# A change to a kernel

A Trainium2 kernel in raw Bass. Each change is traced through the code before it is run; then its result is given, and at the end why.

## The inputs

From the reference program:

~~~python
D_MODEL = 1024
BATCH = 1
SEQ = 512
DEPTH = 2
N_EVEN = (DEPTH + 1) // 2
N_ODD = DEPTH // 2
RMS_EPS = 1e-6
ROPE_THETA = 10000.0
Q_BLOCK = 128
GRID_W = 64
D_FF = 2816
A_HEADS = 4
A_DH = 64
A_QK = A_HEADS * 2 * A_DH
A_V = A_HEADS * 2 * A_DH
B_HEADS = 8
B_DH = 64
B_W = B_HEADS * B_DH
NA_ROWS = 8
NA_COLS = 16
C_WIDTH = 512
C_BLOCKS = 8
C_BW = C_WIDTH // C_BLOCKS
CONV_W = 4
RG_C = 8.0
D_HEADS = 8
D_NOPE = 64
D_ROPE = 32
D_VDIM = 64
D_Q_RANK = 256
D_KV_RANK = 128
EVEN_IN = 2 * A_QK + A_V + 3 * B_W
EVEN_MIX = A_V + B_W
ODD_IN = 2 * C_WIDTH + D_Q_RANK + D_KV_RANK + D_ROPE
ODD_MIX = C_WIDTH + D_HEADS * D_VDIM
kernel_name = "hybrid_diff_na_rglru_mla_encoder"
~~~

The reference program's inputs, by name, type and shape:

~~~text
x: float32 [1, 512, 1024]
ffn1_norm: float32 [2, 1024]
ffn1_wg: float32 [2, 1024, 2816]
ffn1_wu: float32 [2, 1024, 2816]
ffn1_wd: float32 [2, 2816, 1024]
mix_norm: float32 [2, 1024]
ffn2_norm: float32 [2, 1024]
ffn2_wg: float32 [2, 1024, 2816]
ffn2_wu: float32 [2, 1024, 2816]
ffn2_wd: float32 [2, 2816, 1024]
final_norm: float32 [1024]
ev_w_in: float32 [1, 1024, 3072]
ev_w_out: float32 [1, 1024, 1024]
diff_lam: float32 [1, 4, 64]
diff_subln: float32 [1, 128]
na_rpb: float32 [1, 8, 15, 31]
od_w_in: float32 [1, 1024, 1440]
od_w_out: float32 [1, 1024, 1024]
conv_w: float32 [1, 4, 512]
conv_b: float32 [1, 512]
rg_wa: float32 [1, 2, 8, 64, 64]
rg_ba: float32 [1, 2, 512]
rg_wx: float32 [1, 2, 8, 64, 64]
rg_bx: float32 [1, 2, 512]
rg_lam: float32 [1, 2, 512]
mla_gq: float32 [1, 256]
mla_gkv: float32 [1, 128]
mla_wuq: float32 [1, 256, 768]
mla_wukv: float32 [1, 128, 1024]
~~~

## The kernel

This version passes the check below. Parts that the changes do not touch are left out, as marked.

~~~python
from contextlib import ExitStack
import numpy as np
import concourse.bass as bass
from concourse import mybir
ACT = mybir.ActivationFunctionType
ALU = mybir.AluOpType
AX = mybir.AxisListType.X
F32 = mybir.dt.float32
F32R = mybir.dt.float32r
P = 128
SEQ, D, FF = 512, 1024, 2816
KD = D // P
TT = SEQ // P
NF = FF // P
PAIRS = NF // 2
# ... lines 16 to 29 left out
NS = 3
WARM = 14
RP = PAIRS - NS
# ... lines 33 to 39 left out
def build_trunk(nc, xT, units, gains, consts, colvec, lamvec, rpb, ident_d, perm_d, rope_a, rope_d, masks_d, last_gain, out):
    ctx = ExitStack()
    with ctx:
        def sem(name):
            return ctx.enter_context(nc.semaphore(name))
# ... lines 45 to 77 left out
        mc = sb("mc", [P, 2, 3, HALF], F32, ffn_mem)
# ... lines 79 to 196 left out
        ones_set = sem("ones_set")
        raw_in = [sem("raw_in0"), sem("raw_in1")]
        w_hi = sem("w_hi")
        w_lo = sem("w_lo")
        w_hi_part = sem("w_hi_part")
        w_lo_part = sem("w_lo_part")
        w_half = sem("w_half")
        w_front_hi = sem("w_front_hi")
        w_front_lo = sem("w_front_lo")
        x_new = sem("x_new")
        xg_hi = sem("xg_hi")
        xg_lo = sem("xg_lo")
        sq_done = sem("sq_done")
        sq_sum = sem("sq_sum")
        ssum_done = sem("ssum_done")
        std_done = sem("std_done")
        rstd = sem("rstd")
        tg_done = sem("tg_done")
        silu_done = sem("silu_done")
        s2_done = sem("s2_done")
        xn_done = sem("xn_done")
        xg_free = sem("xg_free")
        s_sum = sem("s_sum")
        s_hi = sem("s_hi")
        s_lo = sem("s_lo")
# ... lines 222 to 227 stand in the diff
        y_done = sem("y_done")
        xt_done = sem("xt_done")
        xt_read = sem("xt_read")
        fnorm = sem("fnorm")
        out_v = sem("out_v")
        out_a = sem("out_a")
        stored = sem("stored")
        setup = sem("setup")
        even_in = sem("even_in")
        def split_hi(act, c, p=0, n=UNIT):
            act.wait_ge(raw_in[c % 2], 16 * p + 16 * (c // 2 + 1))
            if c >= 2:
                act.wait_ge(w_half, 4 * p + 2 * (c - 1))
            nc.scalar.activation(wh[:, c % 2, 0:n], raw[:, c % 2, 0:n], ACT.Copy).then_inc(w_hi, 1)
        def split_lo(dve, c, p=0, n=UNIT):
            dve.wait_ge(w_hi, 2 * p + c + 1)
            nc.vector.tensor_tensor(wl[:, c % 2, 0:n], raw[:, c % 2, 0:n], wh[:, c % 2, 0:n].bitcast(F32),
                                    ALU.subtract).then_inc(w_lo, 1)
        def strip(buf, q):
            return buf.rearrange("p (m c) -> p m c", m=2)[:, :, q * 256:(q + 1) * 256]
        def start_act(act):
            act.wait_ge(ones_set, 1)
            nc.scalar.activation(mc[:, 0, 0, 0:1], ones[:, 0:1], ACT.Copy)
            act.wait_ge(gain_in, 16)
            for q in range(4):
# ... lines 253 to 264 left out
        def start_dve(dve):
# ... lines 266 to 275 left out
            for n, h in enumerate((4, 2, 1)):
# ... lines 277 to 281 left out
                nc.vector.tensor_tensor(dst, xn[:, 0:h, :], xn[:, h:2 * h, :], ALU.add).then_inc(sq_sum, 1 if h > 1 else 5)
# ... lines 283 to 332 left out
        def finish_dve(dve, n, scale, last_unit, held=KD, split=None, b0=0):
            for b in range(b0, KD):
# ... lines 335 to 340 left out
                nc.vector.scalar_tensor_tensor(x[:, b, :], ps[:, b, :], scale, x[:, b, :],
                                               ALU.mult, ALU.add).then_inc(x_new, 1)
# ... lines 343 to 349 left out
            nc.vector.scalar_tensor_tensor(xgl[:, b, :], x[:, b, :], gain[:, n * KD + b:n * KD + b + 1],
                                           xgh[:, b, :].bitcast(F32), ALU.mult, ALU.subtract).then_inc(xg_lo, 1)
        def finish_act(act, n, last_unit=None, held=KD, split=None, blocks=range(KD)):
            for b in blocks:
                if b == KD // 2 and split is not None:
                    split_hi(act, split)
                if n:
                    act.wait_ge(x_new, 8 * (n - 1) + b + 1)
                else:
                    act.wait_ge(x_in[b // 2], 16)
                if n < 6 and b < held:
                    if b >= 6 and last_unit is not None:
                        act.wait_ge(w_half, 2 * (last_unit + 1))
                    nc.scalar.activation(xgh[:, b, :], x[:, b, :], ACT.Copy,
                                         scale=gain[:, n * KD + b:n * KD + b + 1]).then_inc(xg_hi, 1)
                if b == 0 and n:
                    act.wait_ge(ssum_done, n)
                if b == 1 and n:
                    act.wait_ge(sq_sum, 7 * n)
                if b >= 3:
                    act.wait_ge(sq_sum, 7 * n + b - 2)
                dst = acc[:, :] if b == 0 else sqt[:, b % 2, :]
                nc.scalar.activation(dst, x[:, b, :], ACT.Square).then_inc(sq_done, 1)
            for b in range(held, KD):
# ... lines 374 to 381 stand in the diff
                nc.gpsimd.tensor_tensor(acc[:, :], acc[:, :], sqt[:, b % 2, :], ALU.add).then_inc(sq_sum, 1)
        def norm_pe(pe, n, bank):
            pe.wait_ge(sq_sum, 7 * (n + 1))
            nc.tensor.matmul(ps[:, bank, :], ones[:, :], acc[:, :], start=True, stop=True).then_inc(ssum_done, 1)
        def norm_act(act, n, bank):
            act.wait_ge(ssum_done, n + 1)
            if n:
                act.wait_ge(rstd, n)
            nc.scalar.activation(std, ps[:, bank, :], ACT.Sqrt, bias=col(C_EPS),
                                 scale=1.0 / D).then_inc(std_done, 1)
        def norm_dve(dve, n):
            dve.wait_ge(std_done, n + 1)
            nc.vector.reciprocal(rB[:, :], std).then_inc(rstd, 1)
        def gate_bank(p):
            return 5 if p == 1 else 0
        def ffn_up_pe(pe, f, B, n, p):
            c0, c1 = B + 2 * p, B + 2 * p + 1
            if c0:
                pe.wait_ge(w_lo, c0 + 1)
            if p == 0:
                block_T2(pe, (ps[:, 0, :], ps[:, 1, :]), c0, 8 * n, P, 1024)
                if n:
                    norm_pe(pe, n, 4)
            else:
# ... lines 406 to 420 left out
            q = j % 7
            half = B % 2 if q < 4 else 1 - B % 2
            return buf[:, half, (q % 4) * 512:(q % 4 + 1) * 512]
        def operand(B, j):
            x_, a, _ = STEPS[j]
            return ws[:, a, :] if a < A11 else raw[:, (B + x_) % 2, (a - A11) * 512:(a - A11 + 1) * 512]
        def right(b, k):
            if b < B11:
                return tmh[:, b, k, :], tml[:, b, k, :]
            i = (B11, B21, B22).index(b)
            h, l = right_tiles(i)
            return h[:, k, :], l[:, k, :]
        def right_tiles(i):
            if i:
                return (b21h[:, :, :], b21l[:, :, :]) if i == 1 else (b22h[:, :, :], b22l[:, :, :])
            return tuple(m[:, :, :].rearrange("p k s -> p (k s)")[:, 48:48 + 4 * HALF].rearrange("p (k n) -> p k n", k=4)
                         for m in (xgh, xgl))
        def left_count(f, r, j):
            return (38 + 12 * RP) * f + 7 + 12 * r + j + 1 - (j >= 7)
        def prod_wait(eng, f, B, r, j):
            if j in (10, 13):
                eng.wait_ge(w_half, 2 * (B + 2 * NS + 2 * r) + (2 if j == 10 else 4))
            else:
                eng.wait_ge(s_prod, (24 + 12 * RP) * f + 12 * r + j + 1 - (j > 10))
# ... lines 445 to 451 stand in the diff
                pe.wait_ge(s_lo, (38 + 12 * RP) * f + 11)
            else:
                pe.wait_ge(s_lo, left_count(f, r, j))
            if a == A11 and not first:
                pe.wait_ge(s_comb, combs - 4)
            if first and j == 0:
                pe.wait_ge(tg_done, 2 * NS * (f + 1))
            if first and j == 3:
                pe.wait_ge(a32_done, 22 * f + 2 * NS)
            if a == S2:
                pe.wait_ge(s_copy, copies + 1)
            if a == S1:
                pe.wait_ge(s_copy, copies + 2)
            if a == A22:
                pe.wait_ge(s_comb, combs + 2)
            bank = 4 * x_ + {A11: 0, S2: 0, S1: 0, A12: 1, S3: 2, A22: 2, S4: 3}[a]
            lh, ll = slot(wh, B, j), slot(wl, B, j)
            for k in range(4):
                mm = three(ps[:, bank, 0:HALF], lh[:, k * P:(k + 1) * P], ll[:, k * P:(k + 1) * P], *right(b, k),
                           k == 0 and a in (A11, A12, S3, S4), k == 3, a in (S2, S1, A22))
            mm.then_inc(*((w_half, 2) if j in (10, 13) else (s_prod, 1)))
        def prods_pe(pe, f, B, r):
            for j in range(N_STEP):
                prod_pe(pe, f, B, r, j)
        def left_hi(act, f, B, r, j):
# ... lines 477 to 485 left out
            if a < A11:
                act.wait_ge(s_sum, (24 + 8 * RP) * f + 4 + 8 * r + 4 * x_ + a + 1)
# ... lines 488 to 493 left out
            first = isinstance(r, int) and r == 0
            if a == A22:
                dve.wait_ge(w_hi, B + 2 * NS + 2 * r + x_ + 1)
            else:
                dve.wait_ge(s_hi, left_count(f, r, j) - (1 if first and j < 4 else 0))
            ins = nc.vector.tensor_tensor(slot(wl, B, j), operand(B, j), slot(wh, B, j).bitcast(F32), ALU.subtract)
            ins.then_inc(w_lo if a == A22 else s_lo, 1)
        def left_sum(dve, f, B, r, x_, i):
            first = isinstance(r, int) and r == 0
            c = B + 2 * NS + x_
            q = [raw[:, c % 2, n * 512:(n + 1) * 512] for n in range(4)]
            u, v, op = ((q[2], q[3], ALU.add), (ws[:, S1, :], q[0], ALU.subtract),
                        (q[0], q[2], ALU.subtract), (q[1], ws[:, S2, :], ALU.subtract))[i]
            if i == 0:
                dve.wait_ge(raw_in[c % 2], 16 * r + 16 * (c // 2 + 1))
            if x_:
                dve.wait_ge(s_lo, left_count(f, r, (4, 2, 3, 5)[i]) - (1 if first and i in (1, 2) else 0))
            elif not first:
                dve.wait_ge(s_lo, left_count(f, r - 1, (10, 8, 11, 12)[i]))
            if i in (1, 3):
                dve.wait_ge(s_sum, (24 + 8 * RP) * f + 4 + 8 * r + 4 * x_ + i)
            nc.vector.tensor_tensor(ws[:, i, :], u, v, op).then_inc(s_sum, 1)
        def copy_act(act, f, B, r, j):
            x_, a, _ = STEPS[j]
            prod_wait(act, f, B, r, j)
# ... lines 519 to 525 stand in the diff
            j = ((1, 4, 5, 7), (9, 11, 12, 13))[x_][i]
            m, cols = ((0, slice(0, HALF)), (1, slice(HALF, SEQ)), (0, slice(HALF, SEQ)), (1, slice(0, HALF)))[i]
            bank, part = ((1, 0), (2, 2), (3, 2), (2, 1))[i]
            prod_wait(dve, f, B, r, j)
            dve.wait_ge(s_copy, (12 + 6 * RP) * f + 6 * r + 3 * x_ + (1, 3, 3, 3)[i])
            if x_ == 0:
                if i == 0:
                    dve.wait_ge(silu_done, 22 * f + 2 * NS + 2 * r)
                dst = tg[:, m, cols]
            else:
# ... lines 536 to 542 stand in the diff
        def prods_act(act, f, B, r, r_next, c_down=None):
            for j in range(N_STEP):
                if j in (0, 2, 4, 6, 8, 10):
                    copy_act(act, f, B, r, j)
                if j == 10 and r_next is None:
                    back_hi(act, c_down)
                if j == 6:
                    silu_act(act, f, r, 0)
                if j == 8:
                    silu_act(act, f, r, 1)
                    if r_next is None:
                        two_hi(act, f, c_down, 0)
                if j == 9 and r_next is None:
                    prod_wait(act, f, B, r, 8)
                    front_hi(act, c_down)
                if j + 6 < N_STEP:
                    left_hi(act, f, B, r, j + 6)
                elif r_next is not None:
                    left_hi(act, f, B, r_next, j + 6 - N_STEP)
        def prods_dve(dve, f, B, r, r_next, c_down=None):
            for j in range(N_STEP):
                i = {1: (0, 0), 4: (0, 1), 5: (0, 2), 7: (0, 3), 9: (1, 0), 11: (1, 1), 12: (1, 2), 13: (1, 3)}.get(j)
                if i is not None:
                    comb_dve(dve, f, B, r, *i)
                if j >= 12:
# ... lines 568 to 582 left out
        def right_sums(dve, f):
            b = [xn[:, 4 * (i // 2):4 * (i // 2) + 4, HALF * (i % 2):HALF * (i % 2 + 1)] for i in range(4)]
            done = (24 + 8 * RP) * f
# ... lines 586 to 594 left out
        def sums_hi(act, f, t):
            act.wait_ge(s_sum, (24 + 8 * RP) * f + (1, 3, 3, 4)[t])
            nc.scalar.activation(tmh[:, t], tm32[:, t], ACT.Copy).then_inc(s_hi, 1)
        def sums_lo(dve, f, t):
            dve.wait_ge(s_hi, (38 + 12 * RP) * f + t + 1)
# ... lines 600 to 603 left out
            h, _, x32 = right_part(i)
            nc.scalar.activation(h, x32, ACT.Copy).then_inc(s_hi, 1)
        def right_lo(dve, f, i):
            dve.wait_ge(s_hi, (38 + 12 * RP) * f + (11, 5, 6)[i])
            h, l, x32 = right_part(i)
            nc.vector.tensor_tensor(l, x32, h.bitcast(F32), ALU.subtract).then_inc(s_lo, 1)
        def a_part(i, k2):
            return (ash[:, k2, :], asl[:, k2, :]) if i % 2 == 0 else (tah[:, k2, :], tal[:, k2, :])
        def a_tile(i, k2, j=0):
            return a32[:, bass.ds(2 * i + 4 * j + k2, 1), :]
        def a_hi_act(act, f, i, j=0):
            for k2 in range(2):
                act.wait_ge(a32_done, 22 * f + 2 * i + 4 * j + k2 + 1)
                if i == 0 and k2 == 0 and isinstance(j, int):
                    act.wait_ge(s_lo, left_count(f, RP - 1, 12))
                nc.scalar.activation(a_part(i, k2)[0], a_tile(i, k2, j), ACT.Copy).then_inc(a_hi, 1)
        def a_lo_dve(dve, f, i, j=0):
            for k2 in range(2):
                dve.wait_ge(a_hi, 26 * f + 2 * i + 4 * j + k2 + 1)
                h, l = a_part(i, k2)
                nc.vector.tensor_tensor(l, a_tile(i, k2, j), h.bitcast(F32), ALU.subtract).then_inc(a_lo, 1)
        def down_pe(pe, f, c, i, j=0):
            s = c % 2
            pe.wait_ge(w_lo, 2 * j + c + 1)
            pe.wait_ge(a_lo, 26 * f + 2 * i + 4 * j + 2)
# ... lines 629 to 635 stand in the diff
                mm.then_inc(w_half, 1)
        def down_last_pe(pe, c, src):
            s = c % 2
            pe.wait_ge(w_lo, c + 1)
            for b in range(KD):
                for k2 in range(2):
                    o = k2 * D + b * P
                    mm = three(ps[:, b, :], wh[:, s, o:o + P], wl[:, s, o:o + P], *src(k2), False, k2 == 1)
                if b < KD - 1:
                    mm.then_inc(y_done, 1)
                else:
                    mm.then_inc(w_half, 2)
        def two_place(f, p):
            return p if f < 3 or p < 6 else p + 1 if p < 12 else 13
        def d_base_sum(f):
            return (24 + 8 * RP) * f + 4 + 8 * RP
        def d_base_lo(f):
            return (38 + 12 * RP) * f + 7 + 12 * RP
        def d_base_prod(f):
            return (24 + 12 * RP) * f + 12 * RP
# ... lines 656 to 662 stand in the diff
            return buf[:, c % 2, UNIT // 2:UNIT]
        def front_hi(act, c):
            act.wait_ge(raw_in[c % 2], 16 * (c // 2 + 1))
            nc.scalar.activation(front(wh, c), front(raw, c), ACT.Copy).then_inc(w_front_hi, 1)
        def back_hi(act, c):
            act.wait_ge(w_half, 2 * (c - 1))
            nc.scalar.activation(back(wh, c), back(raw, c), ACT.Copy).then_inc(w_hi, 1)
        def front_lo(dve, c, n):
            dve.wait_ge(w_front_hi, n)
            nc.vector.tensor_tensor(front(wl, c), front(raw, c), front(wh, c).bitcast(F32),
                                    ALU.subtract).then_inc(w_front_lo, 1)
        def back_lo(dve, c, n):
            dve.wait_ge(w_hi, c + 1)
            dve.wait_ge(w_front_lo, n)
            nc.vector.tensor_tensor(back(wl, c), back(raw, c), back(wh, c).bitcast(F32), ALU.subtract).then_inc(w_lo, 1)
        def two_tile(f, p):
            p = two_place(f, p)
            return 20 if p == 13 else 8 + 2 * p if p < 7 else 8 + 2 * (p - 7)
        def two_part(f, p, k2):
            p = two_place(f, p)
            if p == 13:
                return ash[:, k2, :], asl[:, k2, :]
            if p < 7:
                k = (6 if p % 2 == 0 else 2) + k2
                return xgh[:, k, :], xgl[:, k, :]
# ... lines 688 to 712 left out
        def half_unit_pe(pe, f, c, i, p0, k, b0, first, last):
            s = (c + i) % 2
            for p in (p0, p0 + 1):
                pe.wait_ge(a_lo, 26 * f + 2 * p + 2)
                for k2 in range(2):
                    for b in range(4):
                        o = ((p - p0) * 2 + k2) * 512 + b * P
                        mm = three(ps[:, b0 + b, :], wh[:, s, o:o + P], wl[:, s, o:o + P], *two_part(f, p, k2),
                                   first and p == p0 and k2 == 0, last and p > p0 and k2 == 1)
                mm.then_inc(w_half, 1)
        def phases_pe(pe, f, c, n):
            pe.wait_ge(s_comb, d_base_comb(f) - 4)
            for i in range(3):
                pe.wait_ge(w_lo, c + i + 1)
                half_unit_pe(pe, f, c, i, 2 * i, 4, 0, i == 0, f == 3 and i == 2)
            pe.wait_ge(s_comb, d_base_comb(f))
            for j in range(N_STEP):
                d_prod_pe(pe, f, c + 3, 0, j)
            if f == 3:
                last_phase_pe(pe, c)
                return
            pe.wait_ge(w_lo, c + 6)
            pe.wait_ge(a_lo, 26 * f + 14)
            s = (c + 5) % 2
# ... lines 737 to 743 stand in the diff
                               b >= 4 and k2 == 0, b < 4 and k2 == 1)
                if b < 4:
                    mm.then_inc(y_done, 1)
                elif b in (4, 7):
                    mm.then_inc(w_half, 1)
            for i, p0 in ((6, 7), (7, 9)):
                pe.wait_ge(w_lo, c + i + 1)
                half_unit_pe(pe, f, c, i, p0, 4, 4, False, False)
            pe.wait_ge(x_new, 8 * n + 4)
            for j in range(N_STEP):
                d_prod_pe(pe, f, c + 8, 1, j)
            pe.wait_ge(w_lo, c + 11)
            pe.wait_ge(a_lo, 26 * (f + 1))
            s = (c + 10) % 2
            for b in range(4):
                for k in range(4):
                    o = k * 512 + b * P
                    mm = three(ps[:, 4 + b, :], wh[:, s, o:o + P], wl[:, s, o:o + P], *two_part(f, 11 + k // 2, k % 2),
                               False, k == 3)
# ... lines 763 to 779 stand in the diff
            if i:
                return right_tiles(i)
            return tuple(m[:, 4:6, :].rearrange("p k s -> p (k s)").rearrange("p (k n) -> p k n", k=4)
                         for m in (xgh, xgl))
        def d_right(b, k):
            if b < B11:
                return tmh[:, b, k, :], tml[:, b, k, :]
            h, l = d_right_tiles((B11, B21, B22).index(b))
            return h[:, k, :], l[:, k, :]
        def d_quad(i):
            return a32[:, 4 * (i // 2):4 * (i // 2) + 4, HALF * (i % 2):HALF * (i % 2 + 1)]
        T_PLACE = (0, 3, 1, 2)
        def d_quad_hi(act, f, c, i):
            if i == 0:
                act.wait_ge(a32_done, 22 * f + 8)
                act.wait_ge(w_half, 2 * c)
            nc.scalar.activation(d_right_tiles(i)[0], d_quad((0, 2, 3)[i]), ACT.Copy).then_inc(s_hi, 1)
        def d_quad_lo(dve, f, i):
            dve.wait_ge(s_hi, d_base_lo(f) + i + 1)
            h, l = d_right_tiles(i)
            nc.vector.tensor_tensor(l, d_quad((0, 2, 3)[i]), h.bitcast(F32), ALU.subtract).then_inc(s_lo, 1)
        def d_right_sum(dve, f, i):
            b = [d_quad(q) for q in range(4)]
            dst, u, v = ((b[0], b[1], b[0]), (b[1], b[3], b[1]), (b[3], b[3], b[0]), (b[2], b[2], b[3]))[i]
# ... lines 804 to 829 left out
        def d_prod_pe(pe, f, S, h, j):
            x_, a, b = STEPS[j]
            copies = d_base_copy(f) + 6 * h + 3 * x_
# ... lines 833 to 836 left out
            if a == S2:
                pe.wait_ge(s_copy, copies + 1)
            if a == S1:
                pe.wait_ge(s_copy, copies + 2)
# ... lines 841 to 860 left out
            x_, a, _ = STEPS[j]
            if a == A22:
                dve.wait_ge(w_hi, S + x_ + 1)
            else:
                dve.wait_ge(s_hi, d_left_count(f, h, j))
            ins = nc.vector.tensor_tensor(slot(wl, S, j), operand(S, j), slot(wh, S, j).bitcast(F32), ALU.subtract)
            ins.then_inc(w_lo if a == A22 else s_lo, 1)
        def d_left_sum(dve, f, S, h, x_, i):
            c = S + x_
            q = [raw[:, c % 2, n * 512:(n + 1) * 512] for n in range(4)]
            u, v, op = ((q[2], q[3], ALU.add), (ws[:, S1, :], q[0], ALU.subtract),
                        (q[0], q[2], ALU.subtract), (q[1], ws[:, S2, :], ALU.subtract))[i]
            if i == 0:
                dve.wait_ge(raw_in[c % 2], 16 * (c // 2 + 1))
            if x_:
                dve.wait_ge(s_lo, d_left_count(f, h, (4, 2, 3, 5)[i]))
            elif h:
                dve.wait_ge(s_lo, d_left_count(f, 0, (10, 8, 11, 12)[i]))
            else:
                dve.wait_ge(w_half, 2 * (S - 1))
            if i in (1, 3):
                dve.wait_ge(s_sum, d_base_sum(f) + 4 + 8 * h + 4 * x_ + i)
            nc.vector.tensor_tensor(ws[:, i, :], u, v, op).then_inc(s_sum, 1)
        def d_copy_act(act, f, S, h, j):
# ... lines 885 to 891 stand in the diff
            d_prod_wait(dve, f, S, h, 11 if x_ else 3)
            b = 4 * h + 2 * x_ + 1
            for half in range(2):
# ... lines 895 to 908 stand in the diff
            d_quad_hi(act, f, c, 0)
            d_quad_hi(act, f, c, 1)
            two_hi(act, f, c, 2)
            d_quad_hi(act, f, c, 2)
            two_hi(act, f, c, 3)
            d_sums_hi(act, f, 0)
            d_sums_hi(act, f, 1)
            split_hi(act, c + 2)
            two_hi(act, f, c, 4)
            d_sums_hi(act, f, 2)
            d_sums_hi(act, f, 3)
            two_hi(act, f, c, 5)
            for j in range(6):
                d_left_hi(act, f, c + 3, 0, j)
            d_pair_act(act, f, c, 0, c + 3, c + 5, (6,))
            if f == 3:
                last_phase_act(act, c)
                return
            two_hi(act, f, c, 7)
            two_hi(act, f, c, 8)
            split_hi(act, c + 6)
            finish_act(act, n + 1, blocks=range(0, 4))
            split_hi(act, c + 7)
            two_hi(act, f, c, 9)
# ... lines 933 to 938 left out
                d_left_hi(act, f, c + 8, 1, j)
            d_pair_act(act, f, c, 1, c + 8, c + 10, (11, 12))
            split_hi(act, c + PAIRS)
            finish_act(act, n + 1, blocks=range(4, KD))
        def d_pair_act(act, f, c, h, S, c_next, p_next):
            for j in range(N_STEP):
                if j in (0, 2, 4, 6, 8, 10):
                    d_copy_act(act, f, S, h, j)
                if j in (5, 8) and j // 8 < len(p_next):
                    two_hi(act, f, c, p_next[j // 8])
                if j == 9:
                    d_prod_wait(act, f, S, h, 8)
                    front_hi(act, c_next)
                if j == 10:
                    back_hi(act, c_next)
                if j + 6 < N_STEP:
                    d_left_hi(act, f, S, h, j + 6)
        def last_phase_act(act, c):
            two_hi(act, 3, c, 7)
            split_hi(act, c + 6)
            two_hi(act, 3, c, 8)
            two_hi(act, 3, c, 9)
            for j in range(6):
                d_left_hi(act, 3, c + 7, 1, j)
# ... lines 963 to 974 stand in the diff
            for i in range(4):
                d_left_sum(dve, 3, c + 7, 1, 0, i)
            two_lo(dve, 3, 8)
            two_lo(dve, 3, 9)
            for j in range(5):
                d_left_lo(dve, 3, c + 7, 1, j)
# ... lines 981 to 987 stand in the diff
            split_lo(dve, c + 1)
            d_quad_lo(dve, f, 0)
            d_quad_lo(dve, f, 1)
            two_lo(dve, f, 2)
            d_quad_lo(dve, f, 2)
            for i in range(2):
                d_right_sum(dve, f, i)
            two_lo(dve, f, 3)
            for i in range(2, 4):
                d_right_sum(dve, f, i)
            split_lo(dve, c + 2)
            two_lo(dve, f, 4)
            for i in range(2):
                d_sums_lo(dve, f, i)
            for i in range(4):
                d_left_sum(dve, f, c + 3, 0, 0, i)
            two_lo(dve, f, 5)
            for i in range(2, 4):
                d_sums_lo(dve, f, i)
            for j in range(5):
                d_left_lo(dve, f, c + 3, 0, j)
            d_pair_dve(dve, f, 0, c + 3, c + 5, (6,))
            if f == 3:
                last_phase_dve(dve, c)
                return
# ... lines 1013 to 1019 stand in the diff
                                               ALU.mult, ALU.add).then_inc(x_new, 1)
            for b in range(4):
                lo_x(dve, n + 1, b)
            split_lo(dve, c + 7)
            for i in range(4):
                d_left_sum(dve, f, c + 8, 1, 0, i)
            two_lo(dve, f, 9)
            two_lo(dve, f, 10)
            for j in range(4):
                d_left_lo(dve, f, c + 8, 1, j)
            if f == 0:
                setup_dve(dve)
# ... lines 1032 to 1045 stand in the diff
                    d_left_lo(dve, f, S, h, j + 5)
                if j in (7, 9) and j // 9 < len(p_next):
                    two_lo(dve, f, p_next[j // 9])
                if j == 10:
                    front_lo(dve, c_next, 3 * f + h + 2)
                if j == 11:
                    back_lo(dve, c_next, 3 * f + h + 2)
        def o_tile(j):
            return xg32[:, 2 * j:2 * j + 2, :].rearrange("p a s -> p (a s)")
        def o_pair(n):
            h, b = n // 4, n % 4 * 2
            tile = xg32[:, 0:KD, :].rearrange("p (j a) s -> p j (a s)", j=TT)
            return tile[:, 2 * h:2 * h + 2, b * P:(b + 2) * P]
        gain_row = xg32[:, KD:KD + 2, :].rearrange("p a s -> p (a s)")
        def gain_pair(n):
            b = n % 4 * 2
            return gain_row[:, b * P:(b + 2) * P].rearrange("p (o q) -> p o q", o=1).broadcast_to([P, 2, 2 * P])
        def tokens(h):
            return slice(h * HALF, (h + 1) * HALF)
        def final_turn_pe(pe, n, f):
            h, b = n // 4, n % 4 * 2 + f
            pe.wait_ge(x_new, 8 * 5 + 8 * h + b + 1)
            for j in range(2):
                q = (2 * h + j) * P
                mm = nc.tensor.transpose(ps[:, n % 4, (2 * j + f) * P:(2 * j + f + 1) * P], x[:, b, q:q + P],
# ... lines 1071 to 1153 left out
        def final_dve(dve, last_unit):
            for h in range(2):
                for b in range(KD):
# ... lines 1157 to 1160 left out
                    nc.vector.scalar_tensor_tensor(x[:, b, tokens(h)], ps[:, b, tokens(h)], 0.5, x[:, b, tokens(h)],
                                                   ALU.mult, ALU.add).then_inc(x_new, 1)
# ... lines 1163 to 1175 left out
        def final_pool(pool):
            for h in range(2):
                for b in range(1, KD if h == 0 else KD - 1):
# ... lines 1179 to 1181 left out
                    nc.gpsimd.tensor_tensor(acc[:, tokens(h)], acc[:, tokens(h)], sqt[:, b % 2, tokens(h)],
                                            ALU.add).then_inc(sq_sum, 1)
        def ffn_pe(pe, f, B, n, last=False):
# ... lines 1185 to 1187 left out
            with pe.Fori(1, RP) as r:
# ... lines 1189 to 1191 left out
        def ffn_act(act, f, B, n, last):
# ... lines 1193 to 1214 left out
            with act.Fori(1, RP - 1) as r:
                prods_act(act, f, B, r, r + 1)
            c = B + 2 * PAIRS
            prods_act(act, f, B, RP - 1, None, c)
            phases_act(act, f, c, n)
        def ffn_dve(dve, f, B, n, last):
# ... lines 1221 to 1246 left out
                    for i in range(4):
                        left_sum(dve, f, B, 0, 0, i)
                    for j in range(4):
                        left_lo(dve, f, B, 0, j)
                    right_lo(dve, f, 0)
                for m in range(2):
                    dve.wait_ge(w_half, 2 * (B + 2 * p + 1) + m + 1)
                    dve.wait_ge(s2_done, 2 * NS * f + 2 * p + m + 1)
                    nc.vector.tensor_tensor(a32[:, 2 * p + m, :], ps[:, 2 + m, :], sg[:, m, :],
                                            ALU.mult).then_inc(a32_done, 1)
                if p < NS - 1:
                    split_lo(dve, B + 2 * p + 3)
                if p == 0:
                    for k in range(4, KD):
                        normed(k)
            left_lo(dve, f, B, 0, 4)
            c = B + 2 * PAIRS
            prods_dve(dve, f, B, 0, 1)
            with dve.Fori(1, RP - 1) as r:
                prods_dve(dve, f, B, r, r + 1)
            prods_dve(dve, f, B, RP - 1, None, c)
            phases_dve(dve, f, c, n)
        def ffn_pool(pool, f, B, n):
            pool.wait_ge(rstd, n + 1)
# ... lines 1271 to 1278 stand in the diff
        qc_done = sem("qc_done")
        rot_done = sem("rot_done")
        qs_done = sem("qs_done")
        qr_done = sem("qr_done")
        qa_hi = sem("qa_hi")
        qa_lo = sem("qa_lo")
        va_done = sem("va_done")
        rcol_done = sem("rcol_done")
        rcol_read = sem("rcol_read")
        lam_done = sem("lam_done")
        lam_exp = sem("lam_exp")
        sa_done = sem("sa_done")
        mxa_done = sem("mxa_done")
        ea_done = sem("ea_done")
        reca_done = sem("reca_done")
        wa_done = sem("wa_done")
        ta_done = sem("ta_done")
        at_done = sem("at_done")
        pa_done = sem("pa_done")
        oa_done = sem("oa_done")
        ssa_done = sem("ssa_done")
        arms_done = sem("arms_done")
        rsa_done = sem("rsa_done")
        osc_done = sem("osc_done")
# ... lines 1303 to 1374 left out
        def setup_dve(dve):
# ... lines 1376 to 1384 left out
            step(nc.vector.tensor_scalar(SS2, EXPL, 2.0, None, ALU.add))
# ... lines 1386 to 1388 left out
            step(nc.vector.tensor_scalar(POLY, SS2, 1.0 / 13, 1.0 / 11, ALU.mult, ALU.add))
            for k in (9, 7, 5, 3, 1):
                step(nc.vector.tensor_tensor(POLY, POLY, SS2, ALU.mult))
                step(nc.vector.tensor_scalar(POLY, POLY, 1.0 / k, None, ALU.add))
            step(nc.vector.tensor_tensor(POLY, POLY, SS1, ALU.mult))
            step(nc.vector.tensor_scalar(SPT, NLAM, 0.0, None, ALU.max))
            step(nc.vector.scalar_tensor_tensor(SPT, POLY, 2.0, SPT, ALU.mult, ALU.add))
# ... lines 1396 to 1521 left out
        def diff_comb_dve(dve, j):
            dve.wait_ge(reca_done, 2 * j + 2)
            nc.vector.scalar_tensor_tensor(eA[:, j % 3, 0, :], eA[:, j % 3, 1, :], col(C_CF + 2 * (j % 2)),
                                           eA[:, j % 3, 0, :], ALU.mult, ALU.add).then_inc(wa_done, 1)
# ... lines 1526 to 1599 left out
        def na_values_pe(pe, j):
# ... lines 1601 to 1610 left out
            parts = [(tp, slice(0, 2 * P)), (tp + 1, slice(0, 2 * P)), (2 - 2 * tp, inner)]
            for n, (kk, cs) in enumerate(parts):
# ... lines 1613 to 1666 left out
        def wo_first_dve(dve, b):
# ... lines 1668 to 1671 left out
            nc.vector.tensor_tensor(x[:, b, :], ps[:, 7, :], x[:, b, :], ALU.add).then_inc(wo_read, 1)
# ... lines 1673 to 1728 left out
        def na_max_dve(dve, i):
# ... lines 1730 to 1737 left out
            for t in range(2):
                ins = nc.vector.tensor_tensor_reduce(sB[:, i % 2, t, :], ps[:, 4 + i % 2, 256 * t:256 * t + 256], biased[:, t, :],
                                                     -1.0, 3.0e38, ALU.add, ALU.min, col(C_NMX + b + t))
# ... lines 1741 to 1776 left out
        def bm_pool(pool, slot, kind, heads):
# ... lines 1778 to 1782 left out
            nc.gpsimd.tensor_tensor(bm[:, slot, heads, :, :], rel, mk.rearrange("p (h j) c -> p h j c", h=n),
                                    ALU.add).then_inc(bm_done, 1)
# ... lines 1785 to 2111 left out
        def even_dve(dve):
            for i in range(8):
# ... lines 2114 to 2123 left out
                if i == 0:
# ... lines 2125 to 2129 left out
                    nc.vector.tensor_reduce(col(C_LAM, 2), lamp, AX, ALU.add).then_inc(lam_done, 1)
                if i >= 1:
                    qa_dve(dve, i - 1)
                if i == 3:
                    dve.wait_ge(lam_exp, 1)
                    nc.vector.scalar_tensor_tensor(col(C_NLAM), col(C_LAM + 1), -LAM_INIT, col(C_LAM),
                                                   ALU.add, ALU.subtract).then_inc(lam_done, 1)
# ... lines 2137 to 2224 left out
        def qa_dve(dve, i):
# ... lines 2226 to 2231 left out
            nc.vector.tensor_tensor(qs[:, i % 2, :], qs[:, i % 2, :], qc[:, i % 2, :], ALU.add).then_inc(qr_done, 1)
# ... lines 2233 to 2236 left out
        def even_pool(pool):
# ... lines 2238 to 2244 left out
            finish_pool(pool, 2)
# ... lines 2246 to 2442 left out
        def odd_dve(dve):
# ... lines 2444 to 2491 left out
            for g in range(8):
# ... lines 2493 to 2501 left out
                nc.vector.scalar_tensor_tensor(th[:, g, :], sq_of(g), 1.0, th[:, g, :],
                                               ALU.add, ALU.mult).then_inc(vv_done, 1)
# ... lines 2504 to 2511 left out
            def oc_dve(c):
                for g in (2 * c, 2 * c + 1):
                    rev = slice(None, None, -1) if g % 2 else slice(None)
                    dve.wait_ge(bt_done, g + 1)
                    nc.vector.tensor_tensor_scan(bt(g)[:, rev], ra[:, g, rev], bt(g)[:, rev], 0.0,
                                                 ALU.mult, ALU.add).then_inc(h_done, 1)
                dve.wait_ge(h_done, 2 * c + 2)
                nc.vector.tensor_tensor(bt(g), bt(g), bt(g - 1), ALU.add).then_inc(hs_done, 1)
# ... lines 2520 to 2540 left out
        def prep_dve(dve):
            def turned(i, bank, nth):
# ... lines 2543 to 2549 left out
                nc.vector.tensor_tensor(r_sin(i), r_sin(i), r_cos(i), ALU.add).then_inc(r_sum_done, 1)
# ... lines 2551 to 2584 left out
        def conv_dve(dve, k):
            dve.wait_ge(in_read, k + 1)
            dve.wait_ge(pad_done, 2)
            for j in range(4):
                if j == 0:
                    ins = nc.vector.tensor_scalar(u32[:, k, :], xcp[:, k, 0:SEQ], vec(V_CW + k), vec(V_CB + k),
                                                  ALU.mult, ALU.add)
                else:
                    dve.wait_ge(u_done, 4 * k + j)
                    ins = nc.vector.scalar_tensor_tensor(u32[:, k, :], xcp[:, k, j:j + SEQ], vec(V_CW + 4 * j + k),
                                                         u32[:, k, :], ALU.mult, ALU.add)
                ins.then_inc(u_done, 1)
        def odd_pool(pool):
# ... lines 2598 to 2601 left out
            nc.gpsimd.tensor_tensor(sqt[:, 1, :], sqt[:, 0, :], sqt[:, 1, :], ALU.add).then_inc(csq_sum, 1)
# ... lines 2603 to 2614 left out
            finish_pool(pool, 5)
# ... lines 2616 to 2743 left out
def kernel(**inputs):
# ... lines 2745 to 2748 left out
    parts = []
    parts += ffn_units(i["ffn1_wg"][0], i["ffn1_wu"][0], i["ffn1_wd"][0])
    parts += [unit_cols(ev), unit_quarters(i["ev_w_out"][0])]
    parts += ffn_units(i["ffn2_wg"][0], i["ffn2_wu"][0], i["ffn2_wd"][0])
    parts += ffn_units(i["ffn1_wg"][1], i["ffn1_wu"][1], i["ffn1_wd"][1])
# ... lines 2754 to 2766 left out
    parts += [unit_cols(od[:, 0:512]), unit_cols(od[:, 1024:1280]), unit_cols(ckv_kr), gates.reshape(P, UNIT),
              unit_cols(od[:, 512:1024]), padded(ukv), padded(uq), unit_rows(wo)]
    parts += ffn_units(i["ffn2_wg"][1], i["ffn2_wu"][1], i["ffn2_wd"][1], True)
    units = np.concatenate(parts)
# ... lines 2771 to 2797 left out
~~~

## The check

Each version is built for the chip and then run in the instruction-level simulator with its race detector on. The run must end, and the outputs must be finite and agree with the reference within bounds. A version can fail by a data race, a semaphore race, a deadlock, NaN or inf, wrong values, a read of memory that it has not written, or a refusal by the build. The simulator fills memory that was never written with NaN and refuses most reads of bytes that still belong to an earlier tile.

## Change 1, to the kernel above

~~~diff
--- before.py
+++ after.py
@@ -222,6 +222,7 @@
         s_prod = sem("s_prod")
         s_copy = sem("s_copy")
         s_comb = sem("s_comb")
+        x_chain = sem("x_chain")
         a32_done = sem("a32_done")
         a_hi = sem("a_hi")
         a_lo = sem("a_lo")
@@ -374,8 +375,8 @@
                 act.wait_ge(w_half, 2 * (last_unit + 1))
                 nc.scalar.activation(xgh[:, b, :], x[:, b, :], ACT.Copy,
                                      scale=gain[:, n * KD + b:n * KD + b + 1]).then_inc(xg_hi, 1)
-        def finish_pool(pool, n):
-            for b in range(1, KD):
+        def finish_pool(pool, n, blocks=range(1, KD)):
+            for b in blocks:
                 pool.wait_ge(sq_done, 8 * n + b + 1)
                 if b >= 2:
                     pool.wait_ge(sq_sum, 7 * n + b - 1)
@@ -445,7 +446,7 @@
         def prod_pe(pe, f, B, r, j):
             x_, a, b = STEPS[j]
             first = isinstance(r, int) and r == 0
-            copies, combs = (12 + 6 * RP) * f + 6 * r + 3 * x_, (16 + 8 * RP) * f + 8 * r + 4 * x_
+            copies, combs = (12 + 6 * RP) * f + 6 * r + 3 * x_, (8 + 8 * RP) * f + 8 * r + 4 * x_
             if a == A22:
                 pe.wait_ge(w_lo, B + 2 * NS + 2 * r + x_ + 1)
             elif first and j < 2:
@@ -519,7 +520,7 @@
             nc.scalar.activation(mc[:, x_, (A11, S2, S1).index(a), :], ps[:, 4 * x_, 0:HALF],
                                  ACT.Copy).then_inc(s_copy, 1)
         def silu_act(act, f, r, m):
-            act.wait_ge(s_comb, (16 + 8 * RP) * f + 8 * r + 3 + m)
+            act.wait_ge(s_comb, (8 + 8 * RP) * f + 8 * r + 3 + m)
             act.wait_ge(a32_done, 22 * f + 2 * NS + 2 * r - 1 + m)
             nc.scalar.activation(sg[:, m, :], tg[:, m, :], ACT.Silu).then_inc(silu_done, 1)
         def comb_dve(dve, f, B, r, x_, i):
@@ -536,7 +537,7 @@
                 dst = a32[:, bass.ds(2 * NS + 2 * r + m, 1), cols]
             nc.vector.tensor_tensor(dst, ps[:, 4 * x_ + bank, 0:HALF], mc[:, x_, part, :], ALU.add).then_inc(s_comb, 1)
         def a_dve(dve, f, r, m):
-            dve.wait_ge(s_comb, (16 + 8 * RP) * f + 8 * r + 7 + m)
+            dve.wait_ge(s_comb, (8 + 8 * RP) * f + 8 * r + 7 + m)
             dve.wait_ge(silu_done, 22 * f + 2 * NS + 2 * r + m + 1)
             a = a32[:, bass.ds(2 * NS + 2 * r + m, 1), :]
             nc.vector.tensor_tensor(a, a, sg[:, m, :], ALU.mult).then_inc(a32_done, 1)
@@ -629,7 +630,7 @@
             for k2 in range(2):
                 for b in range(KD):
                     if i == 0 and k2 == 0 and isinstance(j, int) and b in (0, 4):
-                        pe.wait_ge(s_comb, ((16 + 8 * RP) * f + 8 * RP) - (0 if b else 4))
+                        pe.wait_ge(s_comb, ((8 + 8 * RP) * f + 8 * RP) - (0 if b else 4))
                     o = k2 * D + b * P
                     mm = three(ps[:, b, :], wh[:, s, o:o + P], wl[:, s, o:o + P], *a_part(i, k2),
                                i == 0 and isinstance(j, int) and k2 == 0, False)
@@ -656,7 +657,7 @@
         def d_base_copy(f):
             return (12 + 6 * RP) * f + 6 * RP
         def d_base_comb(f):
-            return (16 + 8 * RP) * f + 8 * RP
+            return (8 + 8 * RP) * f + 8 * RP
         def front(buf, c):
             return buf[:, c % 2, 0:UNIT // 2]
         def back(buf, c):
@@ -737,7 +738,7 @@
             for b in range(KD):
                 if b == 4:
                     pe.wait_ge(s_copy, d_base_copy(f) + 6)
-                    pe.wait_ge(s_comb, d_base_comb(f) + 8)
+                    pe.wait_ge(s_comb, d_base_comb(f) + 4)
                 for k2 in range(2):
                     o = k2 * D + b * P
                     mm = three(ps[:, b, :], wh[:, s, o:o + P], wl[:, s, o:o + P], *two_part(f, 6, k2),
@@ -763,17 +764,17 @@
                 mm.then_inc(*((y_done, 1) if b < 3 else (w_half, 2)))
         def last_phase_pe(pe, c):
             pe.wait_ge(s_copy, d_base_copy(3) + 6)
-            pe.wait_ge(s_comb, d_base_comb(3) + 6)
+            pe.wait_ge(s_comb, d_base_comb(3) + 4)
             for i, p0 in ((5, 6), (6, 8)):
                 pe.wait_ge(w_lo, c + i + 1)
                 half_unit_pe(pe, 3, c, i, p0, 4, 4, i == 5, False)
-            pe.wait_ge(s_comb, d_base_comb(3) + 12)
+            pe.wait_ge(s_comb, d_base_comb(3) + 8)
             for j in range(N_STEP):
                 d_prod_pe(pe, 3, c + 7, 1, j)
             pe.wait_ge(w_lo, c + 10)
             half_unit_pe(pe, 3, c, 9, 10, 4, 4, False, False)
             pe.wait_ge(s_copy, d_base_copy(3) + 12)
-            pe.wait_ge(s_comb, d_base_comb(3) + 20)
+            pe.wait_ge(s_comb, d_base_comb(3) + 12)
             pe.wait_ge(a_lo, 26 * 4)
             final_pe(pe, c + 10, lambda k2: two_part(3, 12, k2))
         def d_right_tiles(i):
@@ -885,7 +886,7 @@
             x_, a, _ = STEPS[j]
             d_prod_wait(act, f, S, h, j)
             if h and a == A11:
-                act.wait_ge(s_comb, d_base_comb(f) + 4 * x_ + 4)
+                act.wait_ge(x_chain, 8 * f + 2 * x_ + 2)
             nc.scalar.activation(mc[:, x_, (A11, S2, S1).index(a), :], d_bank(h, x_, a), ACT.Copy,
                                  scale=0.5).then_inc(s_copy, 1)
         def d_shared_dve(dve, f, S, h, x_):
@@ -895,14 +896,14 @@
                 cols = slice(half * HALF, (half + 1) * HALF)
                 nc.vector.scalar_tensor_tensor(x[:, b, cols], d_bank(h, x_, S3), 0.5, x[:, b, cols],
                                                ALU.mult, ALU.add).then_inc(s_comb, 1)
-        def d_chain_dve(dve, f, h, x_):
-            dve.wait_ge(s_copy, d_base_copy(f) + 6 * h + 3 * x_ + 3)
+        def chain_add_pool(pool, f, h, x_):
+            pool.wait_ge(s_copy, d_base_copy(f) + 6 * h + 3 * x_ + 3)
             for m in range(2):
                 if m:
-                    dve.wait_ge(s_comb, d_base_comb(f) + (12 if f == 3 else 8) * h + 4 * x_ + 2)
+                    pool.wait_ge(s_comb, d_base_comb(f) + (8 if f == 3 else 4) * h + 2 * x_ + 2)
                 xb = x[:, 4 * h + 2 * x_ + m, :].rearrange("p (a n) -> p a n", a=2)
                 parts = mc[:, x_, 1:3, :] if m else mc[:, x_, 0:3:2, :]
-                nc.vector.tensor_tensor(xb, xb, parts, ALU.add).then_inc(s_comb, 1)
+                nc.gpsimd.tensor_tensor(xb, xb, parts, ALU.add).then_inc(x_chain, 1)
         def phases_act(act, f, c, n):
             two_hi(act, f, c, 1)
             split_hi(act, c + 1)
@@ -963,12 +964,14 @@
             d_pair_act(act, 3, c, 1, c + 7, c + 9, (10, 11))
             two_hi(act, 3, c, 12)
             split_hi(act, c + 10)
+            act.wait_ge(x_chain, 8 * 3 + 8)
             final_act(act)
         def last_phase_dve(dve, c):
             two_lo(dve, 3, 7)
             split_lo(dve, c + 6)
             dve.wait_ge(w_half, 2 * (c + 5))
-            dve.wait_ge(s_comb, d_base_comb(3) + 8)
+            dve.wait_ge(s_comb, d_base_comb(3) + 4)
+            dve.wait_ge(x_chain, 8 * 3 + 4)
             for b in range(4):
                 nc.vector.scalar_tensor_tensor(x[:, b, :], ps[:, b, :], 0.5, x[:, b, :],
                                                ALU.mult, ALU.add).then_inc(s_comb, 1)
@@ -981,7 +984,8 @@
             d_pair_dve(dve, 3, 1, c + 7, c + 9, (10, 11))
             two_lo(dve, 3, 12)
             split_lo(dve, c + 10)
-            dve.wait_ge(s_comb, d_base_comb(3) + 20)
+            dve.wait_ge(s_comb, d_base_comb(3) + 12)
+            dve.wait_ge(x_chain, 8 * 3 + 8)
             final_dve(dve, c + PAIRS - 1)
         def phases_dve(dve, f, c, n):
             two_lo(dve, f, 1)
@@ -1013,7 +1017,8 @@
             two_lo(dve, f, 7)
             two_lo(dve, f, 8)
             split_lo(dve, c + 6)
-            dve.wait_ge(s_comb, d_base_comb(f) + 8)
+            dve.wait_ge(s_comb, d_base_comb(f) + 4)
+            dve.wait_ge(x_chain, 8 * f + 4)
             for b in range(4):
                 dve.wait_ge(y_done, 7 * n + b + 1)
                 nc.vector.scalar_tensor_tensor(x[:, b, :], ps[:, b, :], 0.5, x[:, b, :],
@@ -1032,14 +1037,13 @@
             d_left_lo(dve, f, c + 8, 1, 4)
             d_pair_dve(dve, f, 1, c + 8, c + 10, (11, 12))
             split_lo(dve, c + PAIRS)
-            dve.wait_ge(s_comb, d_base_comb(f) + 16)
+            dve.wait_ge(s_comb, d_base_comb(f) + 8)
+            dve.wait_ge(x_chain, 8 * f + 8)
             finish_dve(dve, n + 1, 0.5, c + PAIRS - 1, b0=4)
         def d_pair_dve(dve, f, h, S, c_next, p_next):
             for j in range(N_STEP):
                 if j in (5, 12):
                     d_shared_dve(dve, f, S, h, j // 12)
-                if j in (6, 13):
-                    d_chain_dve(dve, f, h, j // 13)
                 if j < 4:
                     d_left_sum(dve, f, S, h, 1, j)
                 if j + 5 < N_STEP:
@@ -1271,8 +1275,14 @@
             for m in range(2 * NS):
                 pool.wait_ge(silu_done, 22 * f + m + 1)
                 nc.gpsimd.tensor_tensor(sg[:, m % 2, :], sg[:, m % 2, :], rB[:, :], ALU.mult).then_inc(s2_done, 1)
+            for x_ in range(2):
+                chain_add_pool(pool, f, 0, x_)
             if n < 5:
-                finish_pool(pool, n + 1)
+                finish_pool(pool, n + 1, range(1, 4))
+            for x_ in range(2):
+                chain_add_pool(pool, f, 1, x_)
+            if n < 5:
+                finish_pool(pool, n + 1, range(4, KD))
             else:
                 final_pool(pool)
         q32_done = sem("q32_done")
~~~

### Trace

1. Hunks in order.
- 222: new semaphore `x_chain`.
- 374: `finish_pool` takes `blocks`.
- 445, 519, 536, 629, 656: the per-FFN `s_comb` stride goes from 16+8·RP to 8+8·RP in `prod_pe`, `silu_act`, `a_dve`, `down_pe` and `d_base_comb`.
- 737, 763: PE `s_comb` targets in `phases_pe` and `last_phase_pe`.
- 885: the ACT wait before overwriting `mc` moves to `x_chain`.
- 895: `d_chain_dve` becomes `chain_add_pool` on GpSimd, touching `x` and `mc`.
- 963, 981, 1013, 1032: ACT and DVE waits on `x_chain`, with new `s_comb` targets.
- 1032, second part: the chain calls leave `d_pair_dve`.
- 1271: Pool order becomes chain h=0, squares 1..3, chain h=1, squares 4..7 (or `final_pool`).

2. Does the `s_comb` stride match its increments? `comb_dve` gives 4 per `x_`, so 8 per r and 8·RP per FFN. `d_shared_dve` runs at j=5 and j=12 with two halves each, so 4 per pair and 8 per FFN. The chain no longer contributes. The total is 8+8·RP for f=0,1,2. For f=3 four more come from `last_phase_dve`, but no later FFN follows. With base B(f) = (8+8·RP)f + 8·RP, f=1, r=0 starts at exactly 8+8·RP. `prod_pe` at A22 waits `combs + 2`, met by the first two combs of that `x_`. The stride agrees.

3. Targets for f<3. After h=0 the count is B+4: x_=0 gives 2, x_=1 gives 2. `phases_pe` before b=4 waits `d_base_comb(f) + 4`, so every DVE read of the h=0 products in banks 4..7 is finished; ACT's reads are covered by `s_copy ... + 6`. The chain never read PSUM, so dropping it from this wait exposes no bank. The DVE final wait, +8, is 4+4.

4. Targets for f=3. After h=0 the count is B+4, and `last_phase_pe` waits +4. The old +6 was shared 2, chain 2, shared 2, which is the same point. The four adds over b=0..3 in `last_phase_dve` bring it to B+8, and PE's h=1 products wait +8. The h=1 shared updates bring it to B+12, and PE and DVE wait +12. All three targets can be reached and none is early.

5. The Pool chain's own waits. It waits `s_copy` at base + 6h + 3x_ + 3. For h=0 that is +3, +6; for h=1, +9, +12. ACT copies all three parts of `mc[:, x_]` for a given `x_` before that count, since `d_copy_act` makes three copies per `x_`. For m=1 it waits `s_comb` at base + (8 or 4)h + 2x_ + 2. h=0 gives +2 and +4. h=1 gives +6 and +8 for f<3, and +10 and +12 for f=3. Each is the value right after both halves of `d_shared_dve` wrote x[:, 4h+2x_+1], the block m=1 updates. For m=0 the block is 4h+2x_, which the shared update does not touch.

6. Is the earlier content of x ordered before Pool's m=0 write? Previous writers are DVE's finish instructions. ACT's `finish_act` waits `x_new` for each block, and the same ACT queue later issues the copies whose `s_copy` Pool waits on. The Trainium skill gives ACT a strict FIFO. DVE's `lo_x` reads feed `xg_lo`, and the products that PE sends to ACT need still later DVE results through `s_lo` and `w_lo`. No reader of x[0] or x[2], the blocks that m=0 writes, is open when the h=0 chain starts.

7. Readers and writers after the chain. For b<4, DVE waits `s_comb` +4 and `x_chain` 8f+4. Pool's h=0 chain increments `x_chain` four times per FFN (2 per `x_`), so 8f+4 means all of x[0..3] is written. For b>=4 the wait is 8f+8. ACT's squares and PE's transposes wait `x_new`, issued after those DVE waits. While Pool writes x[4..7] in h=1, DVE's shared update writes x[5] and x[7]; Pool touches x[5] and x[7] only behind `s_comb`. The blocks are otherwise disjoint.

8. `mc` overwrite. For h=1, ACT's A11 copy waits `x_chain` 8f + 2x_ + 2: at x_=0, 8f+2; at x_=1, 8f+4. These are the counts after Pool's h=0 reads of `mc[:, 0]` and `mc[:, 1]`. S2 and S1 come after A11 on ACT, since PE waits `copies + 1` and `copies + 2` for them. The copies of FFN f+1 write `mc` again without a direct wait. Could they pass Pool's h=1 reads? DVE waits 8f+8 before its blocks 4..7, and the next FFN's norm needs the squares of those blocks. That chain closes it, and the `ffn_mem` overlay in the attention layers is reached through the same `x_new`. Loads that might be issued into that overlay earlier stand on left-out lines.

9. Can Pool's new order block? Take f=0, n=0. Pool waits for h=0 copies, which ACT issues in `d_pair_act` h=0; these need only PE products. DVE waits `x_chain` 4 before b<4 and Pool needs nothing further from DVE than the h=0 shared updates, which come earlier in DVE order. Then `finish_pool(1, range(1,4))` needs `sq_done` 8+2..8+4. ACT runs `finish_act(n + 1, blocks=range(0, 4))` before the h=1 pair, so they come. ACT at b=3 needs `sq_sum` 7+1, given by Pool's b=1.

10. Next, chain h=1 needs ACT's h=1 copies, issued after those four squares; its A11 waits ask for 8f+2 and 8f+4, already given. Then DVE gets 8f+8, writes blocks 4..7, ACT squares them. ACT at b=4 waits 7n'+2, and Pool has already given 3. Pool at b=4 waits `sq_sum` 7n'+3, exactly that. b=7 ends at 7n'+7. No cycle. The accumulation on `acc` still has a semaphore wait between consecutive Pool additions, as the Trainium skill's GPSIMD page demands only for reads across cores.

11. f=3, n=5: Pool does chain h=0, chain h=1, `final_pool`. `last_phase_dve` waits 28 = 8·3+4 after h=0. `last_phase_act` waits 32 before `final_act`; the h=1 copies are earlier on ACT, and the h=1 shared updates are earlier on DVE. Pool needs nothing from `final_act` to reach 32.

12. Operand legality. `nc.gpsimd.tensor_tensor(xb, xb, parts, ALU.add)` has x and `mc`, both SBUF (`mc` is made with `sb`), so the rule that GpSimd cannot touch PSUM is respected. Both views are [128, 2, 256] fp32; 0:3:2 picks parts 0 and 2, 1:3 picks 1 and 2, as before. The output exactly overlays the first input. DVE port contention only costs time.

13. One more semaphore is taken out of the 256 on the core, of which some are reserved; the full count cannot be formed. `x_chain` has one incrementing engine, Pool, and `s_comb` still only DVE, so no wait can be met by mixed increments. Lines 833 to 836, 841 to 860 and 1163 to 1175 are left out; whether they use `s_comb` cannot be seen. Every printed use is rescaled.

14. Weighing. No fault was found. The riskiest new access is Pool's read-modify-write of x[:, 4h+2x_+1] beside DVE's shared update and later adds. It is closed in front by `pool.wait_ge(s_comb, ...+ 2 * x_ + 2)` and behind by `dve.wait_ge(x_chain, 8 * f + 4)` and `8 * f + 8`. The forecast is a pass, with the remaining doubt in left-out lines.

Verdict before the run: it passes the check (chance of passing: 88 in 100).

### Result

The version passed the check.

## Why change 1 passed

A near version failed with a data race:

~~~text
RaceCondition: Single-core race (core 0)
WRITE(mc) without proper synchronization with prior op READ(mc) which is Pool instruction #222, but this WRITE is only synchronized with Pool instructions through #221.
Prior Instruction I-646 :  PL TensorTensor wait:S[s_copy]>=237 out=[dt.float32@x_set+2048:[[4096, 128], [1, 512]]] in=[dt.float32@x_set+2048:[[4096, 128], [1, 512]], dt.float32@mc_set:[[1536, 128], [512, 2], [1, 256]]] op=AluOpType.add  update:S[x_chain]++1
Current Instruction I-13014 : ACT Activation out=[dt.float32@mc_set:[[1536, 128], [1, 1]]] in=[dt.float32@ones_set:[[128, 128], [1, 1]], 0, 1, 0] func=ActivationFunctionType.Sqrt 
~~~

From that version to this one:

~~~diff
--- before.py
+++ after.py
@@ -965,4 +965,5 @@
             two_hi(act, 3, c, 12)
             split_hi(act, c + 10)
+            act.wait_ge(x_chain, 8 * 3 + 8)
             final_act(act)
         def last_phase_dve(dve, c):
~~~

The near version broke at the reuse of `mc` after the last chain of f=3. `chain_add_pool` now reads `mc` on GpSimd, and `final_act` follows on ACT.

The near version lacks only `act.wait_ge(x_chain, 8 * 3 + 8)`. Its message names Pool #222 with `s_copy`>=237. RP = 11 - 3 = 8, so `d_base_copy(3)` = 60·3 + 48 = 228, and 228 + 6 + 3 = 237: h=1, x_=0. The offset 2048 is block 4, so m=0, reading `mc[:, 0, 0:3:2, :]`.

The writer is an ACT Sqrt from `ones` into one column at the start of `mc`, inside part 0 of that read. It has the operands of the small write at the head of `start_act`, which is a Copy and not a Sqrt; that it stands in `final_act` is likely, as the wait in front of `final_act` removes the race, but its line is not printed.

Before the fix, ACT's last `x_chain` wait was the A11 one, 8·3 + 2 + 2 = 28. That covers the four h=0 additions and ends at #221, as the message says. The new wait for 32 covers all four h=1 additions, #222 among them.

The rule comes from the message: a write must be ordered after every earlier read of the same bytes. The message shows that `s_copy` reaching 237 starts Pool's read but does not tell ACT that it ended.

On a chip. No chip run of this version is shown, and a pass in the simulator leaves that open.

The trace in hindsight. The forecast was right. No step's conclusion is found false, but step 6 names only DVE's finish instructions as earlier writers of `x` and leaves out the first FFN, whose `x` comes from the input DMAs. The recounts hold: `s_comb` stride 8+8·RP, f=3 targets +4, +8, +12, and `x_chain` 28 and 32.

The reasons are incomplete at the place that mattered. Step 8 follows `mc` only into the h=1 copies, the next FFN and the attention overlay, and f=3 has no next FFN. Step 11 meets the wait for 32 but tests it only for deadlock. Step 14 ranks the update of `x` as riskiest, while the near version broke on `mc`.

Step 13 left the unprinted `s_comb` uses open, and step 8 the early loads into the overlay; the pass settles both for the simulator. The writer of `mc` after f=3 stands on left-out lines.

To carry over. When reads of a scratch buffer move to another engine, list every later writer of that buffer, small writes after the last loop included, and check that each is ordered after every earlier read of the same bytes by the new reader.
